# A change to a kernel

A Trainium2 kernel in Tile. Each change is traced through the code before it is run; then its result is given, and at the end why.

## The inputs

From the reference program:

~~~python
D_MODEL = 1024
BATCH = 1
SEQ = 512
DEPTH = 1
A_HEADS = 8
A_KV_HEADS = 2
A_HEAD_DIM = 64
IDX_HEADS = 8
IDX_DIM = 64
TOPK_MAX = 256
B_HEADS = 8
B_HEAD_DIM = 64
A_WIDTH = A_HEADS * A_HEAD_DIM
B_WIDTH = B_HEADS * B_HEAD_DIM
MIX_WIDTH = A_WIDTH + B_WIDTH
A_KV_WIDTH = A_KV_HEADS * A_HEAD_DIM
IDX_Q_WIDTH = IDX_HEADS * IDX_DIM
IN_SPLITS = (A_WIDTH, A_KV_WIDTH, A_KV_WIDTH, IDX_Q_WIDTH, IDX_DIM, IDX_HEADS,
             B_WIDTH, B_WIDTH, B_WIDTH, B_HEADS)
IN_COLS = sum(IN_SPLITS)
Q_BLOCK = 128
N_GROUPS = 4
EXPERTS_PER_GROUP = 8
N_EXPERTS = N_GROUPS * EXPERTS_PER_GROUP
TOPK_EXPERT = 2
D_FF_EXPERT = D_MODEL // 4
N_MOD = 6
EPS = 1e-6
GRID_W = 64
CTX_LEN = 256
N_ADA = 6
DIFF_HEADS = 8
DIFF_DH = 64
Q_W = 2 * DIFF_HEADS * DIFF_DH
K_W = 2 * DIFF_HEADS * DIFF_DH
V_W = DIFF_HEADS * 2 * DIFF_DH
ATTN_OUT = V_W
Q_BLK = 128
ROPE_BASE = 10000.0
SGU_CHUNK = 128
SGU_GROUPS = 8
SGU_W = 1024
SGU_GROUP_W = SGU_W // SGU_GROUPS
Z_W = 2 * SGU_W
PEER_HEADS = 8
def setup_inputs(seed=0):
    out = dict(first_inputs(seed))
    for name, value in second_inputs(seed + 1).items():
        if name != "x":
            out[name + "_2"] = value
    return out
def setup_inputs(seed=0):
    import zlib
    import numpy as np
    out = dict(_drawn_inputs(seed))
    spreads = {}
    factors = {'g_out_a': 6.637,
     'g_out_b': 6.79,
     'g_ffn': 6.056,
     'b_group': 8.0,
     'b_router': 6.998,
     'g_final': 3.298,
     'g_pre_mix_2': 6.171,
     'g_post_mix_2': 8.0,
     'g_pre_ffn_2': 2.774,
     'g_post_ffn_2': 64.0,
     'b_gate_2': 8.0,
     'lambda_q1_2': 4.559,
     'lambda_k1_2': 3.015,
     'lambda_q2_2': 8.0,
     'lambda_k2_2': 8.0,
     'subln_g_2': 50.168,
     'sgu_ln_g_2': 21.702,
     'sgu_ln_b_2': 21.769,
     'sgu_b_2': 21.757}
    for name, (base, spread) in spreads.items():
        noise = np.random.default_rng([zlib.crc32(name.encode()), seed]).standard_normal(out[name].shape)
        drawn = base * np.exp(spread * noise) if base else spread * noise
        out[name] = __import__('jax').numpy.asarray(drawn.astype(out[name].dtype))
    for name, factor in factors.items():
        out[name] = (out[name] * factor).astype(out[name].dtype)
    return out
~~~

## The kernel

This version passes the check below. Parts that the changes do not touch are left out, as marked.

~~~python
from contextlib import ExitStack
import numpy as np
import concourse.bass as bass
import concourse.bacc as bacc
import concourse.tile as tile
from concourse import mybir
from concourse.bass_utils import run_bass_kernel_spmd
F32 = mybir.dt.float32
F32R = mybir.dt.float32r
BF16 = mybir.dt.bfloat16
I32 = mybir.dt.int32
U32 = mybir.dt.uint32
# ... lines 13 to 15 left out
PSUM = bass.MemoryType.PSUM
# ... lines 17 to 20 left out
KC = 8
NEG = -1e30
SENT = -3e38
_COLS = [("c", 8), ("b_ada", 48), ("g_mix", 8), ("g_out", 8), ("g_ffn", 8), ("g_final", 8),
# ... lines 25 to 35 left out
def prep(x):
# ... lines 37 to 39 left out
    vec = {k: v[k].reshape(-1) for k in ("c", "b_ada", "g_mix", "g_ffn", "g_final", "c_2", "c_ctx_2", "b_ada_2",
# ... lines 41 to 45 left out
    a["w_ada"] = wtiles(v["w_ada"][0])
# ... lines 47 to 83 left out
    a["w_ada_2"] = wtiles(v["w_ada_2"][0])
# ... lines 85 to 117 left out
def emit(tc, nc, I, O, dbg=None):
    es = ExitStack()
# ... lines 120 to 122 left out
class Build:
    def __init__(self, tc, nc, I, O, es, dbg):
        self.tc, self.nc, self.I, self.O, self.es, self.dbg = tc, nc, I, O, es, dbg or {}
        self.lo_pool = 0
        self.cuts = 2
    def pool(self, name, bufs=1, **kw):
        return self.es.enter_context(self.tc.tile_pool(name=name, bufs=bufs, **kw))
# ... lines 130 to 132 left out
    def col(self, name, i=0, n=1):
        o = COL[name][0]
        return self.cols[:, o + i:o + i + n]
# ... lines 136 to 150 left out
    def rload(self, src, width=256, kc=KC):
        pool, k = self.turn_of(self.raw, self.nraw)
        self.nraw += 1
        raw = pool.tile([128, kc, width], F32, name="raw", tag="raw", bufs=k)
        self.nc.sync.dma_start(raw, src)
        return raw
    def parts(self, raw, width=256, kc=KC):
# ... lines 158 to 163 left out
        for i in range(self.cuts):
            sl = slice(i * n, i * n + n)
            nc.scalar.copy(hi[:, sl], raw[:, sl])
            (nc.vector, nc.vector if i == 0 else nc.gpsimd, nc.gpsimd)[self.lo_pool].tensor_tensor(
                lo[:, sl], raw[:, sl], hi[:, sl], op=ALU.subtract)
# ... lines 169 to 171 left out
    def mm3(self, ps, lh, ll, rh, rl, kc=KC, first=True, last=True):
        mm = self.nc.tensor.matmul
        for k in range(kc):
            mm(ps, lh(k), rh(k), start=first and k == 0, stop=False)
            mm(ps, lh(k), rl(k), start=False, stop=False)
            mm(ps, ll(k), rh(k), start=False, stop=last and k == kc - 1)
    def rstd_bc(self, src, n, pool, psum, eps=1e-6, width=D):
        nc = self.nc
        acc = pool.tile([128, n], F32, name="rs_acc", tag="s2k", bufs=self.nsk)
        for k in range(KC):
            if k == 0:
                nc.scalar.activation(acc, src[:, 0], AF.Square)
            else:
                sq = pool.tile([128, n], F32, name="rs_sq", tag="s2k", bufs=self.nsk)
# ... lines 186 to 188 left out
        ps = psum.tile([128, 512], F32, name="mm")
        for b in range(nb):
            nc.tensor.matmul(ps[:, b:b + 1], acc[:, b * 128:(b + 1) * 128], self.ones[:, 0:1], start=True, stop=True)
        r = pool.tile([128, nb], F32, name="rs_r", bufs=2)
        nc.scalar.activation(r, ps[:, :nb], AF.Sqrt, bias=self.eps6[:, 0:1], scale=1.0 / width)
        nc.vector.reciprocal(r, r)
        pb = psum.tile([128, 512], F32, name="mm")
# ... lines 196 to 210 left out
    def rows_out(self, i, cols, wk, **kw):
        nc = self.nc
        p = self.ps.tile([128, 512], F32, name="mm")
        n = 128 * len(cols)
        for j, c in enumerate(cols):
            nc.tensor.transpose(p[:KC, 128 * j:128 * j + 128], c, self.ident)
        s = wk.tile([KC, n], F32, name=f"rows{i}", **kw)
        nc.vector.tensor_copy(s, p[:KC, :n])
        for j in range(len(cols)):
            nc.sync.dma_start(self.rowd[i + j].rearrange("(k n) -> k n", k=KC), s[:, 128 * j:128 * j + 128])
    def row_of(self, dst, i):
        self.nc.sync.dma_start(dst, self.rowd[i:i + 1].to_broadcast([128, D]))
    def rows2(self, wk):
        A = wk.tile([128, 2, KC], F32, name="A46")
        for i, (c, g) in enumerate(((16, "g_post_mix_2"), (40, "g_post_ffn_2"))):
            self.nc.vector.tensor_tensor(A[:, i], self.mod2[:, c:c + 8, 0], self.col(g, 0, 8), op=ALU.mult)
        self.rows_out(2, [A[:, 0], A[:, 1]], wk)
    def flip(self, x, pool, bufs=2):
# ... lines 229 to 233 left out
    def run(self):
        nc, I, tc = self.nc, self.I, self.tc
# ... lines 236 to 257 left out
        self.mod = self.cp.tile([128, 48], F32, name="mod")
# ... lines 259 to 265 left out
        if first > 0:
            nc.sync.dma_start(self.mod, I["mod"])
            nc.sync.dma_start(self.mod2, I["mod2"])
        self.pes = ExitStack()
        if first <= 2:
            xes = ExitStack()
            xp = xes.enter_context(tc.tile_pool(name="xp", bufs=1, side="right"))
# ... lines 273 to 275 left out
            wes, hes = ExitStack(), ExitStack()
            self.nraw = self.nhl = 0
            self.raw = [(wes.enter_context(tc.tile_pool(name="raw", bufs=1, reuse_waits="tile")), 3)]
            self.hilo = [(hes.enter_context(tc.tile_pool(name="hilo", bufs=1, reuse_waits="tile")), 2)]
# ... lines 280 to 282 left out
            mes = ExitStack()
            self.wk2a = mes.enter_context(tc.tile_pool(name="wk2a", bufs=1, side="right", reuse_waits="tile"))
# ... lines 285 to 289 left out
            else:
                mes.close()
                xes.close()
        else:
# ... lines 294 to 296 left out
            with ExitStack() as st:
                wk = st.enter_context(tc.tile_pool(name="tmp0", bufs=1, reuse_waits="tile"))
                pw = st.enter_context(tc.tile_pool(name="tmp0p", bufs=1, space=PSUM))
# ... lines 300 to 304 left out
        self.pes.close()
        if last >= 3:
            self.peer()
    def open_psum(self):
        self.ps = self.pes.enter_context(self.tc.tile_pool(name="ps", bufs=3, space=PSUM, reuse_waits="tile"))
    def ada_parts(self, pq, w, cs, r, first, last):
        nc = self.nc
        raw = self.rload(w)
        for k in range(2):
            for q in range(4):
                nc.tensor.matmul(pq[32 * q:32 * q + 32], cs[:, 4 * k + q, 31 - r:63 - r], raw[:, 4 * k + q],
                                 start=first and k == 0, stop=last and k == 1, tile_position=(0, 32 * q))
    def ada_join(self, pq, wk, bname, mod, runs, tile=None):
        nc, V = self.nc, mod.shape[-1]
        s = wk.tile([128, 256], F32, name="ada_s", tag="s2k", bufs=self.nsk)
        nc.scalar.copy(s, pq)
        for j in range(2):
            ps = tile() if tile else self.ps.tile([128, 512], F32, name="mm")
            nc.tensor.matmul(ps[:, :32], s[:, j * 128:(j + 1) * 128], self.sel[:, :32], start=True, stop=True)
            r = 0
            for t0, n in runs:
                o = COL[bname][0] + 2 * t0
                for v in range(V):
                    nc.vector.tensor_tensor(mod[:, 2 * t0:2 * (t0 + n), v].rearrange("p (t j) -> p t j", j=2)[:, :, j],
                                            ps[:, 16 * v + r:16 * v + r + n],
                                            self.cols[:, o:o + 2 * n].rearrange("p (t j) -> p t j", j=2)[:, :, j], op=ALU.add)
                r += n
    def modulate(self, src, rs, A, B, n, pool, hh, hl, keep=None):
        nc = self.nc
        for k in range(KC):
            t = pool.tile([128, n], F32, name="md_t", tag="s2k", bufs=self.nsk)
# ... lines 336 to 338 left out
            else:
                f = pool.tile([128, n], F32, name="md_f", tag="s2k", bufs=self.nsk)
# ... lines 341 to 343 left out
    def slots(self):
# ... lines 345 to 347 left out
        zt = self.raw[0][0].tile([128, D], F32, name="zeros", tag="raw", bufs=3)
        self.nraw += 1
        nc.gpsimd.memset(zt, 0.0)
        nc.sync.dma_start(self.ydr[self.XB:].rearrange("(a p) d -> p a d", p=128), zt.unsqueeze(1).to_broadcast([128, 9, D]))
    def attention1(self):
        nc, tc, I, hh, hl = self.nc, self.tc, self.I, self.hh, self.hl
        self.nsk = 12
        ctx = ExitStack()
        with ctx:
            ps = self.ps = ctx.enter_context(tc.tile_pool(name="ps1", bufs=2, space=PSUM, reuse_waits="tile"))
            pw = ctx.enter_context(tc.tile_pool(name="ps1b", bufs=1, space=PSUM, reuse_waits="tile"))
            wk = ctx.enter_context(tc.tile_pool(name="wk1", bufs=1, reuse_waits="tile"))
# ... lines 360 to 367 left out
            pq = pw.tile([128, 512], F32, name="pq", bufs=1)[:, :256]
            cs = wk.tile([128, KC, 63], F32, name="silu_c")
            nc.gpsimd.memset(cs, 0.0)
            nc.scalar.activation(cs[:, :, 31], self.col("c", 0, 8), AF.Silu)
            mod = self.mod.unsqueeze(2)
# ... lines 373 to 381 left out
            pw0 = [ps.tile([128, 512], F32, name="mm") for _ in range(2)]
            for h in range(4):
                for r in range(2):
                    self.ada_parts(pq, I["w_ada"][4 * r + h], cs, r, r == 0, r == 1)
                if h == 0:
                    raw = self.rload(I["w_idx"][0], 80)
                    wi = []
                    for k in (0, 4):
                        wi.append([wk.tile([128, 4, 80], F32R, name=n, tag="q", bufs=12) for n in ("wih", "wil")])
                        self.split(*wi[-1], raw[:, k:k + 4])
                    w0 = self.wload(I["w_in"][0])
                self.ada_join(pq, wk, "b_ada", mod, [(h, 1), (4 + h, 1)], lambda: pw.tile([128, 512], F32, name="tr", bufs=2))
                k2 = slice(2 * h, 2 * h + 2)
                nc.vector.scalar_tensor_tensor(A[:, k2], self.mod[:, 8 + 2 * h:10 + 2 * h], 1.0,
                                               self.col("g_mix", 2 * h, 2), op0=ALU.add, op1=ALU.mult)
                for k in range(2 * h, 2 * h + 2):
                    a, c = A[:, k:k + 1], self.mod[:, k:k + 1]
                    f = wk.tile([128, T], F32, name="md_f", tag="s2k", bufs=self.nsk)
# ... lines 400 to 408 left out
            nc.scalar.activation(self.sc2, self.col("c_2", 0, 8), AF.Silu)
            cs2 = wk.tile([128, KC, 63], F32, name="silu_c2")
            nc.gpsimd.memset(cs2, 0.0)
            nc.scalar.activation(cs2[:, :, 31], self.col("c_2", 0, 8), AF.Silu)
            nc.scalar.activation(cs2[:, :, 47], self.col("c_ctx_2", 0, 8), AF.Silu)
            H = lambda k: hh[:, k]
            L = lambda k: hl[:, k]
            def fm(w, m, M=128):
                p = ps.tile([128, 512], F32, name="mm")
# ... lines 418 to 434 left out
            iwbf = wk.tile([128, T], F32, name="iwbf", tag="s2k", bufs=self.nsk)
# ... lines 436 to 451 left out
            for b in range(1, NB):
                n = 128 * (b + 1)
                sc = wk.tile([128, 512], F32, name="score", tag="s2k", bufs=self.nsk)
                score[b] = sc
                for h in range(8):
                    g = ps.tile([128, 512], F32, name="mm")
# ... lines 458 to 462 left out
                    rl = wk.tile([128, 512], F32, name="relu", tag="s2k", bufs=self.nsk)
# ... lines 464 to 473 left out
            for t in range(2):
                wh, wl = self.wload(I["w_in"][2 + t])
                for b in range(NB):
                    p = ps.tile([128, 512], F32, name="mm")
# ... lines 478 to 485 left out
            p = fm(w, 128)
            avt = wk.tile([128, T], F32, name="avt", tag="s2k", bufs=self.nsk)
            nc.scalar.copy(avt, p)
            pt = pw.tile([128, 512], F32, name="tr", bufs=2)
            for b in range(NB):
                nc.tensor.transpose(pt[:, b * 128:(b + 1) * 128], avt[:, b * 128:(b + 1) * 128], self.ident)
            nc.vector.tensor_copy(av, pt.rearrange("p (b c) -> p b c", b=NB))
            fb = wk.tile([1, 8], F32, name="fb")
            nc.sync.dma_start(fb, I["b_forget"])
            pf = pw.tile([128, 512], F32, name="tr", bufs=2)
            nc.tensor.matmul(pf[:, :8], self.ones[0:1, :], fb, start=True, stop=True)
            fbb = wk.tile([128, 8], F32, name="fbb")
            nc.vector.tensor_copy(fbb, pf[:, :8])
            f = wk.tile([128, NB, 8], F32, name="f")
            nc.vector.tensor_tensor(f, iwt[:, :, 8:16], fbb.unsqueeze(1).to_broadcast([128, NB, 8]), op=ALU.add)
            e = wk.tile([128, NB, 8], F32, name="fe")
            nc.scalar.activation(e, f, AF.Abs)
            nc.scalar.activation(e, e, AF.Exp, scale=-1.0)
            nc.scalar.activation(e, e, AF.Ln, bias=1.0)
            nc.vector.tensor_scalar_min(f, f, 0.0)
            nc.vector.tensor_sub(f, f, e)
            self.dump("lf", f)
            pf = pw.tile([128, 512], F32, name="tr", bufs=2)
            for b in range(NB):
                for b2 in range(b + 1):
                    nc.tensor.matmul(pf[:, b * 8:(b + 1) * 8], self.tri if b2 == b else self.ones, f[:, b2],
                                     start=b2 == 0, stop=b2 == b)
            cum = wk.tile([128, NB, 8], F32, name="cum")
            nc.vector.tensor_copy(cum, pf[:, :32].rearrange("p (b c) -> p b c", b=NB))
            cr = [wk.tile([128, NB, 2, 4, 32], BF16, name="cr", tag="s2k", bufs=self.nsk) for _ in range(2)]
            for g in range(2):
                nc.gpsimd.memset(cr[g], 0.0)
                nc.vector.memset(cr[g][:, :, :, :, :6], 1.0)
            for i in range(3):
                for g in range(2):
                    q, k, c = cr[g][:, :, 0, :, 3 + i], cr[g][:, :, 1, :, i], cum[:, :, 4 * g:4 * g + 4]
                    nc.vector.tensor_copy(q, c)
                    nc.vector.tensor_scalar_mul(k, q, -1.0)
                    if i < 2:
                        nc.vector.tensor_sub(c, c, q)
            crt = []
            for g in range(2):
                pc = pw.tile([128, 1024], BF16, name="trb", tag="tr", bufs=2)
                for s in range(2):
                    for b in range(NB):
                        nc.tensor.transpose(pc[:, (s * NB + b) * 128:(s * NB + b + 1) * 128],
                                            cr[g][:, b, s].rearrange("p h c -> p (h c)"), self.identb)
# ... lines 533 to 544 stand in the diff
                                self.ada_join(pq, wk, "b_ada", mod, [(t0, t - t0 + 1)])
                            else:
                                self.ada_join(pq, wk, "b_ada_2", self.mod2, [(t0, t - t0 + 1)])
            def forget(j):
                w = self.wload(I["w_in"][7 + j])
                p = fm(w, 0)
                q = [both(p, i) for i in range(2)]
                yield
                p = fm(w, 128)
                ks = [self.stacked(p, i, qtile("ks")) for i in range(2)]
                yield
                def extra(b, i, lg, n):
                    r0 = 32 * (2 * (j % 2) + i)
                    c6 = crt[j // 2][r0:r0 + 6]
                    nc.tensor.matmul(lg[:, :n], c6[:, b * 128:(b + 1) * 128], c6[:, 512:512 + n], start=False, stop=False)
                    nc.tensor.matmul(lg[:, n - 128:n], self.identb, self.causb, start=False, stop=True)
                V = lambda i, s: bv[:, s, 128 * j + 64 * i:128 * j + 64 * i + 64]
                yield q, ks, extra, V, 4 + j
            def sparse(j):
                if j % 2 == 0:
                    self.wq = self.wload(I["w_in"][5 + j // 2])
                p = fm(self.wq, 128 * (j % 2))
                q = [both(p, i) for i in range(2)]
                yield
                yield
                g = j // 2
                def extra(b, i, lg, n):
                    nc.tensor.matmul(lg[:, :n], al[:, 2 * j + i], al[:, 11 - b:12].rearrange("p b c -> p (b c)"),
                                     start=False, stop=False)
                    nc.tensor.matmul(lg[:, :n], self.identb, self.amask[b][:, :n] if b else self.causb, start=False, stop=True)
                yield q, [ak[g]] * 2, extra, lambda i, s: av[:, s, 64 * g:64 * g + 64], j
            def logits(u, b):
                q, ks, extra, _, _ = u
                n = 128 * (b + 1)
                N = max(n, 256)
                bs = slice(b * 128, (b + 1) * 128)
                rs = wk.tile([128, 2], F32, name="at_rs", bufs=4)
                P = []
                for i in range(2):
                    lg = pw.tile([128, 512], F32, name="lg", bufs=2)
                    nc.tensor.matmul(lg[:, :N], q[i][0][:, bs], ks[i][:, :N], start=True, stop=False)
                    nc.tensor.matmul(lg[:, :N], q[i][1][:, bs], ks[i][:, :N], start=False, stop=False)
                    extra(b, i, lg, n)
                    nm = wk.tile([128, 1], F32, name="at_nm", bufs=4)
                    nc.vector.tensor_reduce(nm, lg[:, :n], axis=AX.X, op=ALU.max, negate=True)
                    x = wk.tile([128, 512], F32, name="at_P", tag="s2k", bufs=self.nsk)
                    nc.scalar.activation(x[:, :n], lg[:, :n], AF.Exp, bias=nm, accum_out=rs[:, i:i + 1])
# ... lines 592 to 596 left out
            def turn(b, P):
                n = 128 * (b + 1)
                PT = []
                for i in range(2):
                    pt = pw.tile([128, 512], F32, name="tr", bufs=2)
                    for s in range(b + 1):
                        nc.tensor.transpose(pt[:, s * 128:(s + 1) * 128], P[i][:, s * 128:(s + 1) * 128], self.ident)
                    x = wk.tile([128, NB, 128], F32, name="at_PT", tag="s2k", bufs=self.nsk)
                    (nc.scalar.copy if i else nc.vector.tensor_copy)(x[:, :b + 1].rearrange("p b c -> p (b c)"), pt[:, :n])
                    PT.append(x)
                return PT
            def values(n, u, b, PT):
                _, _, _, V, c = u
                pv = bank[:, 128 * (n % 2):128 * (n % 2) + 128]
                for s in range(b + 1):
                    for i in range(2):
                        nc.tensor.matmul(pv[64 * i:64 * i + 64], V(i, s), PT[i][:, s], start=s == 0, stop=s == b)
                bs = slice(b * 128, (b + 1) * 128)
                nc.scalar.activation(oT[:, c, bs], pv, AF.Copy, scale=self.col("g_out", c))
                if c % 4 == 0:
                    nc.scalar.activation(sq[:, c // 4, bs], pv, AF.Square)
                else:
                    x = wk.tile([128, 128], F32, name="o_s1", bufs=1)
                    nc.scalar.activation(x, pv, AF.Square)
                    nc.gpsimd.tensor_tensor(sq[:, c // 4, bs], sq[:, c // 4, bs], x, op=ALU.add)
                if c == 3:
                    self.split(hh[:, c, bs], hl[:, c, bs], oT[:, c, bs])
                    p = ps.tile([128, 512], F32, name="mm")
                    for i in range(2):
                        nc.tensor.matmul(p[:, i:i + 1], sq[:, i, bs], self.ones[:, 0:1], start=True, stop=True)
                    nc.vector.tensor_copy(self.ro[:, b], p[:, :2])
            gens = [forget(j) for j in range(4)] + [sparse(j) for j in range(4)]
            for _ in range(2):
                next(gens[0])
            self.ro = self.cp.tile([128, NB, 2], F32, name="ro")
            old, new, n = None, None, 0
            for j, gen in enumerate(gens):
                u = next(gen)
                for b in range(NB):
                    if j == 0 and b:
                        m = 128 * (b + 1)
                        sc = score[b]
                        for r in range(16):
                            m8 = wk.tile([128, 8], F32, name="m8", bufs=2)
                            nc.vector.max(m8, sc[:, :m])
                            nc.vector.match_replace(sc[:, :m], m8, sc[:, :m], SENT)
                        nc.vector.tensor_scalar(self.amask[b][:, :m], sc[:, :m], -2e38, NEG, op0=ALU.is_gt, op1=ALU.mult)
                    P = logits(u, b)
                    if j + 1 < len(gens) and b < 2:
                        next(gens[j + 1])
                    more(1)
                    if n == 23:
                        self.rows_out(0, [self.mod[:, 16:24], self.mod[:, 40:48]], wk, tag="s2k", bufs=self.nsk)
                    if j == 6 and b == 0:
                        self.slots()
                    if j == 7 and b < 2:
                        for c in (4, 5, 6, 7) if b == 0 else (0, 1):
                            self.split(hh[:, c], hl[:, c], oT[:, c])
                    if new:
                        PT = turn(new[2], new[3])
                    if old:
                        values(*old)
                    if j == 7 and b == 2:
                        self.split(hh[:, 2], hl[:, 2], oT[:, 2])
                    old = (new[0], new[1], new[2], PT) if new else None
                    new = (n, u, b, P)
                    n += 1
            PT = turn(new[2], new[3])
            values(*old)
            values(new[0], new[1], new[2], PT)
            self.lo_pool = 0
            nc.gpsimd.tensor_scalar(self.ro, self.ro, 1.0 / 512, 1e-6, op0=ALU.mult, op1=ALU.add)
            nc.gpsimd.tensor_tensor(self.ro, self.ro, self.phalf, op=ALU.pow)
            self.dump("mod", self.mod)
    def out1(self, wes, hes, first, last):
        nc, I, ps, hh, hl = self.nc, self.I, self.ps, self.hh, self.hl
        wk = self.wk2a
        pes = ExitStack()
        pw = pes.enter_context(self.tc.tile_pool(name="ps1c", bufs=1, space=PSUM, reuse_waits="tile"))
        gm = wk.tile([128, 2 * D], F32, name="gate_m", tag="row", bufs=1)
        part = lambda i: gm[:, D + 288 * i:D + 288 * i + 288].rearrange("p (k n) -> p k n", k=KC)
        wr, wa = part(0), part(1)
        nc.sync.dma_start(wr, I["w_rt"])
        br = wk.tile([1, 36], F32, name="br")
        nc.sync.dma_start(br, I["b_rt"])
        self.mc = wk.tile([128, 318], F32, name="mc")
        nc.sync.dma_start(self.mc, I["moe_cst"])
        self.mx = wk.tile([32, 161], F32, name="mx")
        nc.sync.dma_start(self.mx, I["moe_exp"])
        self.logits = wk.tile([128, NB, 36], F32, name="lg")
        self.r2, rr = {}, {}
        A = wk.tile([128, KC], F32, name="A2")
        nc.vector.scalar_tensor_tensor(A, self.mod[:, 32:40], 1.0, self.col("g_ffn", 0, 8), op0=ALU.add, op1=ALU.mult)
        self.A2, B = A, self.mod[:, 24:32]
        nc.vector.tensor_tensor(wa, wr, A.unsqueeze(2).to_broadcast([128, KC, 36]), op=ALU.mult)
        nc.vector.tensor_tensor(wr, wr, B.unsqueeze(2).to_broadcast([128, KC, 36]), op=ALU.mult)
        pr = ps.tile([128, 512], F32, name="mm")
        nc.tensor.matmul(pr[:, :36], self.ones[0:1, :], br, start=True, stop=False)
        for k in range(KC):
            nc.tensor.matmul(pr[:, :36], self.ones, wr[:, k], start=False, stop=k == KC - 1)
        wc = wr[:, 0]
        nc.vector.tensor_copy(wc, pr[:, :36])
        s2 = wk.tile([128, NB, 2], F32, name="x1_ss")
        def route(b, half):
            xs = self.x[:, b, half * 512:half * 512 + 512]
            t = wk.tile([128, D], F32, name="x1w", tag="r4", bufs=4)
            nc.scalar.activation(t[:, :512], xs, AF.Square, accum_out=s2[:, b, half:half + 1])
            if half:
                r = wk.tile([128, 1], F32, name="nm_r1", bufs=4)
                nc.vector.tensor_tensor(r, s2[:, b, 0:1], s2[:, b, 1:2], op=ALU.add)
                nc.scalar.activation(r, r, AF.Sqrt, bias=self.eps6[:, 0:1], scale=1.0 / D)
                nc.vector.reciprocal(r, r)
                self.r2[b] = r
            pt = pw.tile([128, 512], F32, name="tr", bufs=2)
            for c in range(4):
                nc.tensor.transpose(pt[:, c * 128:(c + 1) * 128], xs[:, c * 128:(c + 1) * 128], self.ident)
            xT = t[:, 512:].rearrange("p (k t) -> p k t", k=4)
            nc.scalar.copy(t[:, 512:], pt)
            pr = ps.tile([128, 512], F32, name="mm")
            for k in range(4):
                nc.tensor.matmul(pr[:, :36], xT[:, k], wa[:, 4 * half + k], start=k == 0, stop=k == 3)
            lg = self.logits[:, b]
            if half == 0:
                nc.vector.tensor_copy(lg, pr[:, :36])
            else:
                nc.vector.tensor_tensor(lg, lg, pr[:, :36], op=ALU.add)
                nc.vector.scalar_tensor_tensor(lg, lg, r, wc, op0=ALU.mult, op1=ALU.add)
        if first == 0:
            self.row_of(gm[:, :D], 0)
            for half in range(2):
                w = [self.wload(I["w_out"][2 * half + i]) for i in range(2)]
                cs = slice(half * 512, half * 512 + 512)
                for b in range(NB):
                    bs = slice(b * 128, (b + 1) * 128)
                    if half == 0:
                        ro = wk.tile([128, 2], F32, name="ro", bufs=4)
                        nc.vector.reciprocal(ro, self.ro[:, b])
                        nc.vector.tensor_mul(ro[:, 0:1], ro[:, 0:1], self.ro[:, b, 1:2])
                        rr[b] = ro
                    p = []
                    for g in range(2):
                        p.append(pw.tile([128, 512], F32, name="op", bufs=3))
                        for i in range(2):
                            self.mm3(p[g][:, i * 256:(i + 1) * 256], lambda k: hh[:, 4 * g + k, bs], lambda k: hl[:, 4 * g + k, bs],
                                     lambda k: w[i][0][:, 4 * g + k], lambda k: w[i][1][:, 4 * g + k], kc=4)
                    t = wk.tile([128, 512], F32, name="x1t", bufs=2)
                    nc.scalar.copy(t, p[1])
                    nc.vector.scalar_tensor_tensor(t, p[0], rr[b][:, 0:1], t, op0=ALU.mult, op1=ALU.add)
                    nc.vector.scalar_tensor_tensor(t, t, rr[b][:, 1:2], gm[:, cs], op0=ALU.mult, op1=ALU.mult)
                    nc.vector.tensor_add(self.x[:, b, cs], self.x[:, b, cs], t)
                    if b:
                        route(b - 1, half)
# ... lines 749 to 754 stand in the diff
                route(b, 0)
                route(b, 1)
            self.context()
        else:
            self.context()
        self.dump("x1", self.x)
        hes.close()
        wes.close()
        pes.close()
    def experts1(self, mes):
        nc, tc, I, ps, hh, hl = self.nc, self.tc, self.I, self.ps, self.hh, self.hl
        wk = self.wk2a
        mc, mx = self.mc, self.mx
        e32, thr, b18, w4, i256 = mc[:, 0:32], mc[:, 32:40], mc[:, 40:58], mc[:, 58:62], mc[:, 62:318]
        XB, ydr = self.XB, self.ydr
        ctx = ExitStack()
        with ctx:
            pw = ctx.enter_context(tc.tile_pool(name="ps2b", bufs=1, space=PSUM, reuse_waits="tile"))
            wb = ctx.enter_context(tc.tile_pool(name="wk2b", bufs=1, reuse_waits="tile"))
            ves = ExitStack()
            wv = ves.enter_context(tc.tile_pool(name="wk2v", bufs=1, reuse_waits="tile"))
            self.nch = 0
            self.mid = None
            def weights(*loads):
                ws = [[] for _ in loads]
                for j in range(3 * len(loads)):
                    n, i = (j % 4, j // 4) if len(loads) == 4 else (j // 3, j % 3)
                    w = (wb if self.nch // 6 % 2 else wv).tile([128, 4, 512], F32, name="w", bufs=6)
                    loads[n](w.rearrange("p a n -> p (a n)"), I[f"w_moe{i}"])
                    ws[n].append(w)
                    self.nch += 1
                return ws
            def fixed(e):
                return lambda w, src: nc.sync.dma_start(w, src[e * 128:(e + 1) * 128])
            first = [weights(fixed(n), fixed(n + 1)) for n in (0, 2)]
            lg = self.logits
            gl = lg[:, :, 0:4]
            t = lambda name, *sh: wk.tile([128] + list(sh), F32, name=name)
            bc = lambda x, *sh: x.to_broadcast([128] + list(sh))
            TT, TS, TR = nc.vector.tensor_tensor, nc.vector.tensor_scalar, nc.vector.tensor_reduce
            STT = nc.vector.scalar_tensor_tensor
            gm = t("gm", NB)
            TR(gm, gl, axis=AX.X, op=ALU.max)
            gd = t("gd", NB, 4)
            TT(gd, gl, bc(gm.unsqueeze(2), NB, 4), op=ALU.subtract)
            gw = t("gw", NB, 4)
            TS(gw, gd, 0.0, None, op0=ALU.is_equal)
            w4b = bc(w4.unsqueeze(1), NB, 4)
# ... lines 803 to 806 left out
            TT(oh, w4b, bc(g1.unsqueeze(2), NB, 4), op=ALU.is_equal)
            es_ = t("es", NB, 4, 8)
            TT(es_, lg[:, :, 4:36].rearrange("p b (g e) -> p b g e", g=4), bc(oh.unsqueeze(3), NB, 4, 8), op=ALU.mult)
# ... lines 810 to 820 left out
            TT(eid, eid, bc(g8.unsqueeze(2), NB, 2), op=ALU.add)
            E = wk.tile([128, NB, 2, 32], BF16, name="E")
            TT(E, bc(e32.unsqueeze(1).unsqueeze(1), NB, 2, 32), bc(eid.unsqueeze(3), NB, 2, 32), op=ALU.is_equal)
            Es = wk.tile([128, NB, 32], BF16, name="Es")
            after = TT(Es, E[:, :, 0], E[:, :, 1], op=ALU.add)
            pp = ps.tile([128, 512], F32, name="mm")
# ... lines 827 to 836 left out
            TT(px, E, bc(pp[:, 64:192].rearrange("p (b e) -> p b e", b=NB).unsqueeze(2), NB, 2, 32), op=ALU.mult)
# ... lines 838 to 849 left out
            A, B = self.A2, self.mod[:, 24:32]
# ... lines 851 to 873 left out
            def block(hT, ws, store, midway=None):
                m = 128 // len(ws)
                pg_ = ps.tile([128, 512], F32, name="mm")
                for k in range(KC):
                    if k == 4 and midway:
                        midway()
                    for i, w in enumerate(ws):
                        sl = slice(m * i, m * i + m)
                        mm = nc.tensor.matmul(pg_[sl], hT[:, k, sl], w[k // 4][:, k % 4], start=k == 0, stop=k == KC - 1,
                                              tile_position=(0, m * i))
                        if k == 0 and i == 0 and self.mid:
                            tc.add_manual_dep(mm.ins, self.mid.ins.name, mybir.DependencyInfo(
                                mybir.DependencyClass.NoSync, mybir.DependencyReason.DATA), reason="buffers free early")
                            self.mid = None
                    if k == 3 and midway:
                        self.mid = mm
                a = wb.tile([128, 256], F32, name="act", bufs=1)
                nc.scalar.activation(a, pg_[:, :256], AF.Silu)
# ... lines 892 to 899 left out
                    py = pw.tile([128, 512], F32, name="py", bufs=2)
# ... lines 901 to 907 left out
            def gather(col):
                return lambda w, src: nc.gpsimd.indirect_dma_start(out=w, out_offset=None, in_=src,
                                                                   in_offset=bass.IndirectOffsetOnAxis(ap=col, axis=0))
# ... lines 911 to 928 left out
            pk = ps.tile([128, 512], F32, name="mm")
# ... lines 930 to 993 left out
            for i in range(3):
                px = wk.tile([128, NB, 2, 32], F32, name="px", tag="px", bufs=2)
                v = t(f"look{i}", NB, 2)
                TT(px, E, bc(tbx[:, i].unsqueeze(1).unsqueeze(1), NB, 2, 32), op=ALU.mult)
# ... lines 998 to 1040 left out
            ves.close()
# ... lines 1042 to 1056 left out
    def context(self):
        nc, I, mod, wk = self.nc, self.I, self.mod2, self.wk2a
        TT, TS = nc.vector.tensor_tensor, nc.vector.tensor_scalar
        self.A3 = wk.tile([128, KC, 2], F32, name="A3")
        nc.vector.scalar_tensor_tensor(self.A3, mod[:, 8:16, :], 1.0,
                                       self.col("g_pre_mix_2", 0, 8).unsqueeze(2).to_broadcast([128, KC, 2]),
# ... lines 1063 to 1068 left out
        pl = self.ps.tile([128, 512], F32, name="mm")
# ... lines 1070 to 1079 left out
        ps = self.ps.tile([128, 512], F32, name="mm")
        for i in range(2):
            sq = new("c_sq")
            nc.scalar.activation(sq, ct[i], AF.Square)
            for k in range(4):
                nc.tensor.matmul(ps[:, :256], self.ones, sq[:, k], start=i + k == 0, stop=i == 1 and k == 3)
        rs = wk.tile([128, 512], F32, name="c_rs", tag="x1t", bufs=2)[:, :256]
        nc.scalar.activation(rs, ps[:, :256], AF.Sqrt, bias=self.eps6[:, 0:1], scale=1.0 / D)
        nc.vector.reciprocal(rs, rs)
        self.hcd = self.dr.tile([2, 128, KC, 256], F32, name="hcd")
        for i in range(2):
            x = ct[i]
            TT(x, x, rs.unsqueeze(1).to_broadcast([128, 4, 256]), op=ALU.mult)
            hi, lo = new("c_hi", F32R), new("c_lo", F32R)
            for j in range(4):
                k = 4 * i + j
                a, c = self.A3[:, k:k + 1, 1], mod[:, k:k + 1, 1]
# ... lines 1097 to 1101 left out
    def context_head(self, mes):
        pre = mes.enter_context(self.tc.tile_pool(name="pre", bufs=1, side="right", reuse_waits="tile"))
# ... lines 1104 to 1106 left out
        self.raw, self.hilo, self.nraw, self.nhl, self.lo_pool = [(pre, 2)], [(pre, 1)], 0, 0, 1
        raw = [self.rload(self.I["w_v"][t]) for t in range(2)]
        w = self.parts(raw[0])
        self.v0 = self.context_values(w)
        self.ahead = raw[1]
    def context_values(self, w):
        p = self.ps.tile([128, 512], F32, name="mm")
# ... lines 1114 to 1118 left out
    def block2(self, mes, xes, first):
        nc, tc, I, ps, hh, hl = self.nc, self.tc, self.I, self.ps, self.hh, self.hl
        self.nsk = 4
        TT, TS = nc.vector.tensor_tensor, nc.vector.tensor_scalar
        STT = nc.vector.scalar_tensor_tensor
        mod = self.mod2
        ctx = ExitStack()
        with ctx:
            pool = lambda st, name, bufs=1, **kw: st.enter_context(tc.tile_pool(name=name, bufs=bufs, reuse_waits="tile", **kw))
            ps_tile = lambda: ps.tile([128, 512], F32, name="mm")
            if first == 2:
                self.context_head(mes)
            self.qes = ExitStack()
# ... lines 1132 to 1135 left out
            aes = ExitStack()
            hp = pool(aes, "hp3")
# ... lines 1138 to 1148 left out
            with ExitStack() as st:
# ... lines 1150 to 1158 left out
                for _ in range(2):
                    x = raw2.tile([128, 2, D], F32, name="gy2", tag="raw", bufs=2)
# ... lines 1161 to 1165 left out
                for b in range(NB):
# ... lines 1167 to 1183 left out
                    for k0, pt in self.flip(xs, pa):
                        f = wa.tile([128, 4, 128], F32, name="md_f", tag="x1t", bufs=2)
                        for k in range(4):
                            s_ = pt[:, k * 128:(k + 1) * 128]
                            if k % 2:
                                nc.scalar.activation(f[:, k], s_, AF.Identity, scale=A[:, k0 + k:k0 + k + 1, 0],
                                                     bias=mod[:, k0 + k:k0 + k + 1, 0])
                            else:
                                TS(f[:, k], s_, A[:, k0 + k:k0 + k + 1, 0], mod[:, k0 + k:k0 + k + 1, 0],
# ... lines 1193 to 1209 left out
                self.raw.append((raw2, 2))
# ... lines 1211 to 1221 left out
            mes.close()
            bes = ExitStack()
            self.raw = [(raw2, 2), (pool(bes, "raw2b"), 1)]
            self.hilo = [(pool(bes, "hilo2b"), 1), self.hilo[1]]
            with ExitStack() as st:
                wk = pool(st, "wk3s")
                self.nsk = 6
# ... lines 1229 to 1246 left out
                def ada_late(t):
                    raw = self.rload(I["w_ada_2"][t])
                    acc = wk.tile([128, 256], F32, name="ada_a", bufs=2)
                    TS(acc, raw[:, 0], self.sc2[:, 0:1], None, op0=ALU.mult)
                    for k in range(1, KC):
                        STT(acc, raw[:, k], self.sc2[:, k:k + 1], acc, op0=ALU.mult, op1=ALU.add)
# ... lines 1253 to 1255 left out
                for g in range(8):
# ... lines 1257 to 1260 left out
                    u = wk.tile([128, T], F32, name="u", tag="s2k", bufs=self.nsk)
# ... lines 1262 to 1266 left out
                    m = wk.tile([128, T], F32, name="mx", tag="s2k", bufs=self.nsk)
                    TT(m.rearrange("p (b c) -> p b c", b=NB), pm.rearrange("p (b c) -> p b c", b=NB),
                       bs[:, g].unsqueeze(1).to_broadcast([128, NB, 128]), op=ALU.add)
                    TT(m, m, u, op=ALU.mult)
                    self.split(sh[:, g], sl[:, g], m)
                for j in range(8):
# ... lines 1273 to 1275 left out
                    sg = wk.tile([128, T], F32, name="sg", tag="s2k", bufs=self.nsk)
                    nc.scalar.activation(sg, pg, AF.Sigmoid, bias=self.col("b_gate_2", 8 + j))
                    py = fm(w, 0, lambda k: sh[:, k], lambda k: sl[:, k])
                    t = wk.tile([128, T], F32, name="t1", tag="s2k", bufs=self.nsk)
# ... lines 1280 to 1282 left out
                TT(mod[:, 16:48, 0], late[:, 16:48], self.col("b_ada_2", 16, 32), op=ALU.add)
                self.rows2(wk)
            xes.close()
            with ExitStack() as st:
# ... lines 1287 to 1289 left out
                oes = ExitStack()
                gd = self.dr.tile([128, 4, T], F32, name="gd")
                gates = {}
                def gate(j, dst):
                    if j % 2 == 0:
                        gates[0] = self.wload(I["w_ga"][j // 2])
                    nc.scalar.activation(dst, fm(gates[0], 128 * (j % 2)), AF.Identity, bias=self.col("b_gate_2", j))
# ... lines 1297 to 1303 left out
                TS(g, self.col("subln_g_2"), float(1.0 - (0.8 - 0.6)), None, op0=ALU.mult)
# ... lines 1305 to 1314 left out
            bes.close()
            aes.close()
            self.raw[1] = (pool(self.qes, "raw2c"), 1)
            self.hilo[0] = (pool(self.qes, "hilo2c"), 1)
            with ExitStack() as st:
                wk = pool(st, "wk3y")
                pw = pool(st, "ps3y", space=PSUM)
                self.nsk = 5
                yh = wk.tile([128, KC, T], F32R, name="yh")
                yl = wk.tile([128, KC, T], F32R, name="yl")
                for j in range(8):
                    if j % 2 == 0:
                        w = self.wload(I["w_ba"][j // 2])
                    t = wk.tile([128, T], F32, name="t1", tag="s2k", bufs=self.nsk)
# ... lines 1329 to 1332 left out
                    else:
                        sg = wk.tile([128, T], F32, name="sg", tag="s2k", bufs=self.nsk)
# ... lines 1335 to 1347 left out
                oes.close()
                wes = ExitStack()
# ... lines 1350 to 1352 left out
                for b in range(NB):
# ... lines 1354 to 1357 left out
                    for half in range(2):
# ... lines 1359 to 1363 left out
                        sq = wk.tile([128, 512], F32, name="y_sq", tag="s2k", bufs=self.nsk)
# ... lines 1365 to 1377 left out
                wes.close()
# ... lines 1379 to 1384 left out
    def attn2(self, ps_tile, pool, kc, vc, rope, o, ss, fm, gate, gd):
        nc, tc, I, hh, hl = self.nc, self.tc, self.I, self.hh, self.hl
        TT, TS = nc.vector.tensor_tensor, nc.vector.tensor_scalar
        with ExitStack() as st:
            self.nsk = 4
# ... lines 1390 to 1392 left out
            def roped(p):
                x = wk.tile([128, T], F32, name="rp_x", tag="s2k", bufs=self.nsk)
                y = wk.tile([128, T], F32, name="rp_y", tag="s2k", bufs=self.nsk)
# ... lines 1396 to 1418 left out
            def logits(u, j, b):
# ... lines 1420 to 1423 left out
                for i in range(2):
                    lg = pw.tile([128, 1024], F32, name="lg2", bufs=2)
                    for c0, c1, k in ((0, 512, kk[i]), (512, 768, kc[:, 2 * j + i])):
                        nc.tensor.matmul(lg[:, c0:c1], q[i][0][:, bs], k, start=True, stop=False)
                        nc.tensor.matmul(lg[:, c0:c1], q[i][1][:, bs], k, start=False, stop=True)
# ... lines 1429 to 1439 left out
            def turn(P):
                PT = wk.tile([128, 6, 128], F32, name="a2PT", bufs=2)
                for c0, c1 in ((0, 4), (4, 6)):
                    pt = ps_tile()
                    for x in range(c0, c1):
                        nc.tensor.transpose(pt[:, (x - c0) * 128:(x - c0 + 1) * 128], P[:, x * 128:(x + 1) * 128], self.ident)
                    (nc.scalar.copy if c0 == 0 else nc.vector.tensor_copy)(
                        PT[:, c0:c1].rearrange("p a b -> p (a b)"), pt[:, :(c1 - c0) * 128])
                return PT
            def values(j, b, PT, r):
# ... lines 1450 to 1456 left out
                if j == 7:
                    self.rsqrt(ss[:, b], ss[:, b], 1.0 / 128)
                    TT(o[:, b], o[:, b], ss[:, b].unsqueeze(2).to_broadcast([128, 8, 128]), op=ALU.mult)
# ... lines 1460 to 1493 left out
    def peer_head(self, wk):
        nc, mod = self.nc, self.mod2
        self.A5 = wk.tile([128, KC], F32, name="A5")
        nc.vector.scalar_tensor_tensor(self.A5, mod[:, 32:40, 0], 1.0, self.col("g_pre_ffn_2", 0, 8), op0=ALU.add, op1=ALU.mult)
        self.htd = self.dr.tile([128, D], F32, name="htd")
    def peer_in(self, b, x, wk, pw):
        nc, mod = self.nc, self.mod2
# ... lines 1501 to 1503 left out
        for k0, pt in self.flip(xs, pw):
            f = wk.tile([128, 4, 128], F32, name="md_f", bufs=2)
            for k in range(4):
                s_ = pt[:, k * 128:(k + 1) * 128]
                a, c = self.A5[:, k0 + k:k0 + k + 1], mod[:, 24 + k0 + k:25 + k0 + k, 0]
# ... lines 1509 to 1522 left out
    def peer(self):
        nc, tc, I = self.nc, self.tc, self.I
        self.nsk = 6
        TT, TS, TR = nc.vector.tensor_tensor, nc.vector.tensor_scalar, nc.vector.tensor_reduce
        STT = nc.vector.scalar_tensor_tensor
        mod = self.mod2
# ... lines 1529 to 1531 left out
        ctx = ExitStack()
        with ctx:
            pool = lambda st, name, bufs=1, **kw: st.enter_context(tc.tile_pool(name=name, bufs=bufs, reuse_waits="tile", **kw))
# ... lines 1535 to 1544 left out
            with ExitStack() as st:
# ... lines 1546 to 1562 left out
                pq = [[(pu if h == 0 else pw).tile([128, 512], F32, name="pu" if h == 0 else "mm") for m in range(2)] for h in range(2)]
                for half in range(2):
                    for h in range(2):
                        for m in range(2):
                            query(w[h], pq[h][m], m, half)
                for h in range(8):
# ... lines 1569 to 1571 left out
                    for m in range(2):
                        p = pq[h][m] if h < 2 else query(w, pw.tile([128, 512], F32, name="mm"), m)
                        q = wk.tile([128, T], F32, name="pq", tag="s2k", bufs=3)
                        nc.scalar.copy(q, p)
                        sq = wk.tile([128, T], F32, name="pqs", tag="s2k", bufs=3)
# ... lines 1577 to 1602 left out
                    for i0, i1, n in ((0, 1, 16), (1, 4, 8), (4, 8, 4), (8, 16, 1)):
                        m = i1 - i0
                        TT(cd[:, :, c0:c0 + m * n].rearrange("p b (i j) -> p b i j", i=m),
                           vt[:, :, h, 0, i0:i1].unsqueeze(3).to_broadcast([128, NB, m, n]),
                           vt[:, :, h, 1, :n].unsqueeze(2).to_broadcast([128, NB, m, n]), op=ALU.add)
# ... lines 1608 to 1617 left out
                self.qes.close()
# ... lines 1619 to 1670 left out
                def decode(b):
# ... lines 1672 to 1680 left out
                    TT(gt, gt, gs.unsqueeze(2).to_broadcast([128, 8, 16]), op=ALU.mult)
# ... lines 1682 to 1706 left out
                    for s in range(2):
                        oh = wk.tile([128, 8, 16, 16], F32, name="poh")
                        for h in range(0, 8, 4):
                            hs, sh = slice(h, h + 4), [128, 4, 16, 16]
                            TT(oh[:, hs], ij[s][:, hs].unsqueeze(3).to_broadcast(sh),
                               i16.unsqueeze(1).unsqueeze(1).to_broadcast(sh), op=ALU.is_equal)
                            yield
                            TT(oh[:, hs], oh[:, hs], ixf[:, hs, s].unsqueeze(2).to_broadcast(sh), op=ALU.mult)
# ... lines 1715 to 1740 left out
                iota8 = self.iota.unsqueeze(1).unsqueeze(1).to_broadcast([128, 2, 4, 128])
                hot, G, A = {}, {}, {}
                def onehots(s):
                    if s < NS:
                        t0 = s % 32 * 4
                        hot[s] = wk.tile([128, 2, 4, 128], F32, name="o12", bufs=5)
                        TT(hot[s], iota8, gTs[s // 32][:, 1:3, t0:t0 + 4].unsqueeze(3).to_broadcast([128, 2, 4, 128]),
# ... lines 1748 to 1774 left out
                with tc.manual_schedule():
# ... lines 1776 to 1786 left out
                    for s in range(NS):
                        o = hot.pop(s)
                        pg = pw.tile([128, 512], F32, name="pg", tag=("pg", "mm", "ks")[s % 3], bufs=2)
# ... lines 1790 to 1834 left out
            with ExitStack() as st:
# ... lines 1836 to 1941 left out
    I = {k[3:]: nc.dram_tensor(k, a.shape, mybir.dt.from_np(a.dtype), kind="ExternalInput").ap() for k, a in arrays.items()}
# ... lines 1943 to 1947 left out
~~~

## The check

Each version is built for the chip and then run in the instruction-level simulator with its race detector on. The run must end, and the outputs must be finite and agree with the reference within bounds. A version can fail by a data race, a semaphore race, a deadlock, NaN or inf, wrong values, a read of memory that it has not written, or a refusal by the build. The simulator fills memory that was never written with NaN and refuses most reads of bytes that still belong to an earlier tile. Tile gives a tile its slot at its first write; tiles of one tag take their slots in the order in which the code first writes them, while other ready work may be reordered; a deadlock over slots is found when the kernel is built.

## Change 1, to the kernel above

~~~diff
--- before.py
+++ after.py
@@ -533,12 +533,12 @@
                 c6 = wk.tile([128, 1024], BF16, name=f"c6{g}")
                 nc.vector.tensor_copy(c6, pc)
                 crt.append(c6)
-            rest = [("w_ada_2", t) for t in range(8)] + [("w_ada", t) for t in range(8, 24)]
+            rest = [("w_ada_2", t) for t in range(8)] + [("w_ada", t) for t in range(8, 20)]
             def more(n):
                 for _ in range(n):
                     if rest:
                         name, t = rest.pop(0)
-                        t0, end = (8, t == 23) if name == "w_ada" else (0, t == 7)
+                        t0, end = (8, t == 19) if name == "w_ada" else (0, t == 7)
                         self.ada_parts(pq, I[name][t], cs if name == "w_ada" else cs2, t - t0, t == t0, end)
                         if end:
                             if name == "w_ada":
@@ -749,6 +749,18 @@
                     if half == 0 and b == 2:
                         self.context()
                 route(NB - 1, half)
+            aes = ExitStack()
+            ao = aes.enter_context(self.tc.tile_pool(name="ada_o", bufs=1, reuse_waits="tile"))
+            self.raw = self.raw + [(ao, 1)]
+            c1 = ao.tile([128, KC, 63], F32, name="silu_c")
+            nc.gpsimd.memset(c1, 0.0)
+            nc.scalar.activation(c1[:, :, 31], self.col("c", 0, 8), AF.Silu)
+            pq = ps.tile([128, 512], F32, name="mm")[:, :256]
+            for r in range(4):
+                self.ada_parts(pq, I["w_ada"][20 + r], c1, r, r == 0, r == 3)
+            self.nsk = 1
+            self.ada_join(pq, ao, "b_ada", self.mod.unsqueeze(2), [(20, 4)])
+            aes.close()
         elif first == 1:
             self.slots()
             for b in range(NB):
~~~

### Trace

1. Hunks in order.
 - `rest` loses `("w_ada", 20..23)`. The list shrinks from 24 entries to 20.
 - `end` for `w_ada` moves from `t == 23` to `t == 19`. This changes the accumulation group in `pq` and the run `(t0, t - t0 + 1)` given to `ada_join`.
 - `out1`, in the `first == 0` branch, after the `half` loop: a new pool `ada_o` holds a fourth `raw` slot, `c1` [128, 8, 63] fp32 and `ada_s` (tag `s2k`). `self.raw` gains an entry, `pq` and two join tiles come from PSUM tag `mm`, and `mod[:, 40:48]` is written there. `self.nsk` becomes 1.

2. First trips of `more`. The entries are `w_ada_2` 0..7, then `w_ada` 8..19. `more(1)` runs once per unit `n`, and `n` counts 0..31 (8 generators times NB = 4). Entry 0 goes at n = 0 with r = 0 and start true. Entry 7 goes at n = 7 with r = 7 and stop true, and `ada_join` then fills columns 0..15 of `mod2`. None of this is altered.

3. Middle and last trips. n = 8 takes t = 8, r = 0, with start true on k = 0. n = 13 takes t = 13, r = 5, slice `31 - 5:63 - 5` = 26:58, with the vector's column 31 at row 5. n = 19 takes t = 19, r = 11, slice 20:52, with stop true on k = 1. The group opens once and closes once, so the flags are consistent.

4. The join with run (8, 12): `o = COL["b_ada"][0] + 16`, destination `mod[:, 16:40]` viewed as (t j) with 12 columns per j, source `ps[:, 0:12]`, bias columns o..o+24. All three shapes are [128, 12]. So after n = 19 the columns 16..39 are written. The four joins at h = 0..3, with runs (h, 1) and (4 + h, 1), cover tiles 0..7, that is columns 0..15. Columns 40..47 belong to tiles 20..23, which are no longer in the list.

5. Who reads columns 40..47, and when? Inside `attention1`, in the same unit loop, stands
 `if n == 23: self.rows_out(0, [self.mod[:, 16:24], self.mod[:, 40:48]], wk, tag="s2k", bufs=self.nsk)`.
 Before the change, `more(1)` at n = 23 took entry 23, t = 23, whose join wrote 16..47 immediately ahead of this line. Now `more(1)` at n = 20, 21, 22 and 23 finds `rest` empty and does nothing. The read of 16:24 has its writer at n = 19. The read of 40:48 has no printed writer ahead of it.

6. Could another writer supply the bytes? `nc.sync.dma_start(self.mod, I["mod"])` is under `if first > 0`, while the full run has first = 0, the only branch that runs the added code. The tile is made in `self.cp` as `mod`. Lines 259 to 265 are left out, so an initial fill there cannot be seen and none is assumed. The only other printed writer is the new `ada_join(..., [(20, 4)])` in `out1`.

7. Could dependency tracking make the read wait for that later writer? The read is traced in `attention1`, the write in `out1`. Their relation is a write after a read, so the write waits for the read and never the reverse. No reordering can save the value.

8. Following the bytes: `nc.tensor.transpose(p[:KC, 128:256], mod[:, 40:48], self.ident)` takes never-written SBUF, which the simulator filled with NaN. It writes PSUM, from which `tensor_copy(s, p[:KC, :n])` is to carry it to SBUF and the DMA is to store it to `rowd[1]`. Is row 1 consumed? `rows_out(0, ...)` makes rows 0 and 1. `out1` fetches row 0 with `self.row_of(gm[:, :D], 0)`. The fetch of row 1 lies in left-out lines, but the NaN already appears on the way, at the transpose and the copy. Even if columns 40:48 held some finite fill, row 1 would carry the wrong gate, because nothing rewrites `rowd[1]` after the late join.

9. Does the added block fail earlier, at the build? PSUM: the constructor of `open_psum` has `mm` at 3 banks, and `ps1c` has `tr` 2 and `op` 3, making 8 banks. No new tag is added. `pq` holds one `mm` slot until `nc.scalar.copy(s, pq)`, and the two join tiles take the others. Three slots suffice, so there is no slot cycle. The call to `open_psum` before `out1` is in left-out lines.

10. SBUF: `ada_o` needs 8192 (raw) + 2016 (c1) + 1024 (ada_s), about 11 KiB. `wk1`, with twelve 2 KiB `s2k` slots and more, is already closed, so growth over the peak is unlikely. The full total cannot be formed.

11. `ada_parts` in `out1`: r = 0 gives `c1[:, ., 31:63]` and r = 3 gives 28:60, within 63. All of `c1` is written by `memset` before the Silu writes column 31. The tile positions (0, 32q) match output partitions 32q. They are four column tiles on separate quadrants of one bank, and the Trainium skill's PSUM page says different column tiles may access one bank at the same time and that `first_mm` clears only the written quadrants. The start flags therefore do not disturb each other.

12. The stale `(ao, 1)` in `self.raw` after `aes.close()`: `context_head` reassigns `self.raw` and `self.nraw`, and `block2` reassigns `self.raw` again. No printed `rload` falls between. `aes` closes before `hes` and `wes`, so stack order holds. The GpSimd `memset` touches SBUF only.

13. Weighing. The added block is sound in itself, but it computes the second gate after its only printed reader, the `n == 23` row export. That fault is met on every schedule. Its form follows from the fill: the unwritten columns read as NaN and pass through the transpose, which puts NaN ahead of a plain wrong value. A report as an unwritten read is the nearest alternative, having the same cause. No build refusal or deadlock is seen ahead of it. The forecast is failure by NaN.

Verdict before the run: it produces NaN or inf (chance of passing: 3 in 100).

### Result

The version produced NaN or inf.

~~~text
NonfiniteError: mm_2813 has 1024 nan elements, 50%
~~~

## Trying a fix

Step 8 found it: `mm_2813` is likely the `mm` tile of `rows_out(0, ...)`, whose two transposes write 8 x 256 = 2048 elements; the `mod[:, 40:48]` half is 1024, the message's 50%. Row 1 must leave after the late join. `self.dump("mod", self.mod)` stands early too.

~~~diff
--- before.py
+++ after.py
@@ -647,5 +647,5 @@
                     more(1)
                     if n == 23:
-                        self.rows_out(0, [self.mod[:, 16:24], self.mod[:, 40:48]], wk, tag="s2k", bufs=self.nsk)
+                        self.rows_out(0, [self.mod[:, 16:24]], wk, tag="s2k", bufs=self.nsk)
                     if j == 6 and b == 0:
                         self.slots()
@@ -668,5 +668,4 @@
             nc.gpsimd.tensor_scalar(self.ro, self.ro, 1.0 / 512, 1e-6, op0=ALU.mult, op1=ALU.add)
             nc.gpsimd.tensor_tensor(self.ro, self.ro, self.phalf, op=ALU.pow)
-            self.dump("mod", self.mod)
     def out1(self, wes, hes, first, last):
         nc, I, ps, hh, hl = self.nc, self.I, self.ps, self.hh, self.hl
@@ -761,4 +760,6 @@
             self.nsk = 1
             self.ada_join(pq, ao, "b_ada", self.mod.unsqueeze(2), [(20, 4)])
+            self.rows_out(1, [self.mod[:, 40:48]], ao)
+            self.dump("mod", self.mod)
             aes.close()
         elif first == 1:
~~~

Row 0 leaves at n = 23 from columns written at n = 19, and row 1 leaves after its join. `out1` fetches only row 0, so the fetch of row 1 likely follows. The export adds 512 bytes per partition to `ada_o` and one `mm` tile, taken after `pq` is copied. The remaining risk is a left-out lifetime, such as that of `self.sel`, in the block that the NaN kept from running. A pass is likelier. Chance of passing: 80 in 100.

The patched version passed the check.

The pass confirms that the second gate row may leave after its join. The patched version was not run on a chip. The patch cures the fault and keeps the late join; it gives up the early, joint export of both rows. Moving `self.dump("mod", self.mod)` was not tested alone, and what it does stands in left-out lines, as do the fetch of row 1 and the lifetime of `self.sel`.

## Why change 1 failed

The rule comes from the code: a column of `mod` must be written before `rows_out` exports it, and a later write cannot feed an earlier read. Before the change, `more(1)` at n = 23 ran t = 23 and its join just ahead of the export.

A chip, not run, would export whatever those bytes held, and no printed line rewrites `rowd[1]` afterwards: a wrong second gate row.

The trace in hindsight. The forecast of NaN was right. Step 5 decided it, by finding `rest` empty from n = 20 while the export stays at n = 23, and step 7 closed the escape through reordering. Step 6 left open a fill of `mod` in left-out lines; the NaN shows that columns 40 to 47 had no finite one. Step 8 left the fetch of row 1 unseen. Step 13 calls the row export the only printed reader, but `self.dump("mod", self.mod)` is also given those columns ahead of the late join. Steps 9 and 10 rested partly on left-out lines; the patched version keeps the added block, with one more `mm` tile and 512 bytes per partition in `ada_o`, and met no slot or space fault.

To carry over. When the last items of an incremental work list move to a later phase, find every reader of the results those items produced, including exports keyed to a loop counter, and check that each still comes after its writer.
